# A change to a kernel

A Trainium2 kernel in raw Bass. Each change is traced through the code before it is run; then its result is given, and at the end why.

## The inputs

From the reference program:

~~~python
D_MODEL = 1024
BATCH = 1
SEQ = 512
DEPTH = 1
N_Q_HEADS = 8
N_KV_HEADS = 2
HEAD_DIM = 64
ATTN_WIDTH = N_Q_HEADS * HEAD_DIM
WINDOW = 128
BLOCK = 128
CONV_WIDTH = D_MODEL - ATTN_WIDTH
CONV_K = 3
QKV_COLS = (N_Q_HEADS + 2 * N_KV_HEADS) * HEAD_DIM
IN_COLS = QKV_COLS + 3 * CONV_WIDTH
N_EXPERTS = 32
TOP_K = 4
D_FF = D_MODEL
SWIGLU_ALPHA = 1.702
SWIGLU_LIMIT = 7.0
MOE_BLOCK = 128
EPS = 1e-5
kernel_name = "hymba_conv_swa_sink_alibi_moe"
_drawn_inputs = setup_inputs
def setup_inputs(seed: int = 0) -> dict:
    key = jax.random.key(seed)
    ks = jax.random.split(key, 16)
    f32 = jnp.float32
    nrm = lambda k, shape, scale: jax.random.normal(k, shape, f32) * scale
    return {
        'x': nrm(ks[0], (BATCH, SEQ, D_MODEL), 1.0),
        'g_mix': 1.0 + nrm(ks[1], (DEPTH, D_MODEL), 0.02),
        'w_in': nrm(ks[2], (DEPTH, D_MODEL, IN_COLS), D_MODEL ** -0.5),
        'conv_w': nrm(ks[3], (DEPTH, CONV_K, CONV_WIDTH), CONV_K ** -0.5),
        'sinks': nrm(ks[4], (DEPTH, N_Q_HEADS), 0.5),
        'g_attn_out': 1.0 + nrm(ks[5], (DEPTH, ATTN_WIDTH), 0.02),
        'g_conv_out': 1.0 + nrm(ks[6], (DEPTH, CONV_WIDTH), 0.02),
        'w_out': nrm(ks[7], (DEPTH, D_MODEL, D_MODEL), D_MODEL ** -0.5),
        'g_ffn': 1.0 + nrm(ks[8], (DEPTH, D_MODEL), 0.02),
        'w_router': nrm(ks[9], (DEPTH, D_MODEL, N_EXPERTS), D_MODEL ** -0.5),
        'b_router': nrm(ks[10], (DEPTH, N_EXPERTS), 0.01),
        'w1': nrm(ks[11], (DEPTH, N_EXPERTS, D_MODEL, 2 * D_FF), D_MODEL ** -0.5),
        'b1': nrm(ks[12], (DEPTH, N_EXPERTS, 2 * D_FF), 0.02),
        'w2': nrm(ks[13], (DEPTH, N_EXPERTS, D_FF, D_MODEL), D_FF ** -0.5),
        'b2': nrm(ks[14], (DEPTH, N_EXPERTS, D_MODEL), 0.02),
        'g_final': 1.0 + nrm(ks[15], (D_MODEL,), 0.02),
    }
def setup_inputs(seed=0):
    import zlib
    import numpy as np
    out = dict(_drawn_inputs(seed))
    spreads = {}
    factors = {'b1': 6.77, 'b2': 7.859, 'g_final': 2.865}
    for name, (base, spread) in spreads.items():
        noise = np.random.default_rng([zlib.crc32(name.encode()), seed]).standard_normal(out[name].shape)
        drawn = base * np.exp(spread * noise) if base else spread * noise
        out[name] = __import__('jax').numpy.asarray(drawn.astype(out[name].dtype))
    for name, factor in factors.items():
        out[name] = (out[name] * factor).astype(out[name].dtype)
    return out
~~~

## The kernel

This version passes the check below. Parts that the changes do not touch are left out, as marked.

~~~python
from contextlib import ExitStack
import concourse.bass as bass
from concourse import mybir
F32 = mybir.dt.float32
F32R = mybir.dt.float32r
BF16 = mybir.dt.bfloat16
I32 = mybir.dt.int32
U32 = mybir.dt.uint32
ALU = mybir.AluOpType
ACT = mybir.ActivationFunctionType
AX_X = mybir.AxisListType.X
P = 128
D = 1024
SEQ = 512
TB = SEQ // P
KT = D // P
# ... lines 17 to 24 left out
QKV_TILES = QKV // P
E = 32
TOPK = 4
FF = 1024
SLOT = 2 * FF
W2_SLOTS = 4
W2_K = KT // W2_SLOTS
PER = KT + W2_SLOTS
RING = 16
# ... lines 34 to 48 left out
QUARTER = P // 4
MANY = HALF + QUARTER
# ... lines 51 to 53 left out
OVF_W = 4
TURNS = (0, 2, 1, 3)
W_OUT_LATE = (3, 4, 5)
# ... lines 57 to 62 stand in the diff
    return (at % (HEADS // 2)) * 2 + at // (HEADS // 2)
def layer_kernel(nc, x, g_mix, w_in, conv_w, sinks, g_attn_out, g_conv_out, w_out,
                 g_ffn, w_router, b_router, w1, b1, w2, b2, g_final, out):
    ctx = ExitStack()
    with ctx:
        def sb(name, shape, dt=F32):
            return ctx.enter_context(nc.sbuf_tensor(name, shape, dt))
        def sb_r(name, shape, offset, dt=F32R):
            return nc.alloc_sbuf_tensor_at(name, shape, dt, offset=offset)
        def sem(name):
            return ctx.enter_context(nc.semaphore(name))
        h2_dram = nc.dram_tensor("h2_rows", (SEQ, D), F32).ap()
        list_dram = nc.dram_tensor("slot_list", (LIST_RANKS * E, 2), I32).ap()
        y_dram = nc.dram_tensor("expert_rows", (ROWS, D), F32).ap()
        ovf_dram = nc.dram_tensor("overflow_table", (OVF_ROWS, OVF_W), I32).ap()
        X = sb("X", [P, TB, D])
# ... lines 79 to 85 left out
        ring2 = sb("ring2", [P, W2_SLOTS * SLOT])
        ring2_r = sb_r("ring2_r", [P, W2_SLOTS * SLOT], nc.sbuf_base - W2_SLOTS * SLOT * 4)
# ... lines 88 to 96 left out
        iota_r = sb_r("iota_r", [P, P], nc.sbuf_base - KT * P * 4, F32)
        ones_row = sb_r("ones_row", [1, P], nc.sbuf_base - P * 4, F32)
        pick = sb_r("pick", [P, 2, TB, P], nc.sbuf_base - KT * P * 4 + P * 4, BF16)
# ... lines 100 to 103 left out
        bias_split = sb("bias_split", [3 * E, 2 * FF + D], BF16)
# ... lines 105 to 107 left out
        earlier = sb("earlier", [P, P], BF16)
        ones_bf = sb("ones_bf", [P, P], BF16)
# ... lines 110 to 126 left out
        logit = sb("logit", [P, 2, E])
# ... lines 128 to 130 left out
        top_x = sb("top_x", [P, TB, TOPK])
        rt_small = sb("rt_small", [P, TB, 4])
# ... lines 133 to 139 stand in the diff
        row_f = sb("row_f", [P, TB, TOPK])
        first_row = sb("first_row", [P, TB])
# ... lines 142 to 161 left out
        ps = ctx.enter_context(nc.psum_tensor("ps", [P, 8, 512], F32))
# ... lines 163 to 165 left out
        def weight_tile(m):
# ... lines 167 to 169 left out
            else:
                n, part = (m - QKV_TILES) // 3, (m - QKV_TILES) % 3
                c0 = (1, 2, 0)[part] * CW + n * P
                raw, low, at = w_conv_sb, w_lo_conv, ((n % 2) * 3 + part) * KT * P
# ... lines 174 to 176 left out
        bias_raw = ring1[0:3 * E, spare + HEADS * 2 * P:spare + HEADS * 2 * P + 2 * FF]
# ... lines 178 to 197 left out
        bias_parts = ((bias_raw, 0), (upper[0:3 * E, :], 2 * FF))
# ... lines 199 to 202 left out
        glu_c, lin_c, sig, act_v = (xnT[:, 2 * n:2 * n + 2, :].rearrange("p k t -> p (k t)") for n in range(4))
        def ring(r, n=1):
            return ring_a[:, r:r + n, :] if r < PER else ring_b[:, r - PER:r - PER + n, :]
        y_rows = ring1[:, :].rearrange("p (k t n) -> p k t n", t=TB, k=TOPK)
        X_SUM, X_STD, X_R, A_STD, C_STD, H_SUM, H_STD, H_R, F_SUM, F_STD, F_R = range(0, 11 * TB, TB)
        def width(view, big):
            return view[:, 0:HALF * KT + (QUARTER * KT if big else 0)]
        B_GLU, B_BOTH, B_LIN, B_Y, B_T = 0, 1, 2, 4, 6
        ps_glu = ps[:, B_GLU:B_BOTH + 1, :].rearrange("p b n -> p (b n)")
# ... lines 212 to 216 left out
        slot_in = [sem(f"slot_in{r}") for r in range(RING)]
        dve_step, act_step, pool_step = sem("dve_step"), sem("act_step"), sem("pool_step")
# ... lines 219 to 232 left out
        wout_hi, wout_lo, mix_hi, mix_lo = sem("wout_hi"), sem("wout_lo"), sem("mix_hi"), sem("mix_lo")
        oproj_done, x2_half, std2_ready, h2_ready = sem("oproj_done"), sem("x2_half"), sem("std2_ready"), sem("h2_ready")
# ... lines 235 to 241 stand in the diff
        slots_ready, sel_ready = sem("slots_ready"), sem("sel_ready")
        cur_copied, cur_ready = sem("cur_copied"), sem("cur_ready")
# ... lines 244 to 247 left out
        prod_ready, actv_ready, act_turned = sem("prod_ready"), sem("actv_ready"), sem("act_turned")
# ... lines 249 to 257 left out
        def w1_slot(i, k):
            return i * PER - W2_SLOTS + k if i else k
        def w2_slot(i, k):
            return (i + 1) * PER + W2_SLOTS + k if i < E - 1 else E * PER - W2_SLOTS + k
        arrived = {}
# ... lines 263 to 276 stand in the diff
            return 16 * sum(2 if BIG[i] and i >= STATIC else 1 for i in range(upto + 1))
        def scatters(parity, upto):
# ... lines 279 to 294 left out
        def _(sp):
# ... lines 296 to 329 left out
            for part, c in enumerate(W_OUT_LATE):
                sp.wait_ge(part_done, 3 * (CT - 1) + part + 1)
                load_w_out(c, wout_last if part else wout_late)
            for t in range(TB):
                sp.dma_start(X[:, t, :], x[0, t * P:(t + 1) * P, :]).then_inc(x_in[t], 16)
            def load_w1(e, k, r):
# ... lines 336 to 343 stand in the diff
                if i == 2:
                    sp.wait_ge(order_ready, 1)
                ids.append(sp.value_load(order_row[0:1, i:i + 1], min_val=0, max_val=E - 1))
                for k in range(0, KT, 2):
# ... lines 348 to 356 stand in the diff
                for n in slots:
                    e, k = divmod(n, KT)
# ... lines 359 to 364 left out
            load_first(6, 8)
            sp.wait_ge(oproj_done, 2 * TB)
# ... lines 367 to 380 stand in the diff
                for t in range(TB):
                    sp.dma_start(y_rows[:, k, t, :], y_dram_v[k][:, t, :]).then_inc(yrow_in[k][t], 16)
# ... lines 383 to 389 left out
            def load_overflow(o, i):
                e = sp.value_load(ovf_row[0:1, bass.ds(o * OVF_W, 1)], min_val=0, max_val=E - 1)
# ... lines 392 to 398 stand in the diff
                for k in range(TOPK - 1):
                    load_row(k)
# ... lines 401 to 408 left out
        def _(pe):
            mm = pe.matmul
            def turn_rows(src, bank):
                for k in range(KT):
                    ins = pe.transpose(ps[:, bank + k // 4, (k % 4) * P:(k % 4 + 1) * P],
                                       src[:, k * P:(k + 1) * P], ident[:, :])
# ... lines 415 to 419 left out
            def project(m, bank, done):
                pe.wait_ge(tile_hi, m + 1)
                _, low, high = weight_tile(m)
                for k in range(KT):
                    mm(ps[:, bank, :], high[:, k, :], xnT_hi[:, k, :], start=(k == 0), stop=False)
                if m == 0:
                    pe.wait_ge(xn_lo, 2 * TB)
                for k in range(KT):
                    mm(ps[:, bank, :], high[:, k, :], xnT_lo[:, :, k, :], start=False, stop=False)
                pe.wait_ge(tile_lo, m + 1)
                for k in range(KT):
                    ins = mm(ps[:, bank, :], low[:, k, :], xnT_hi[:, k, :], start=False, stop=(k == KT - 1))
# ... lines 432 to 441 left out
            def scores_of(n, g):
# ... lines 443 to 451 left out
                for j in range(2):
                    for odd in range(2):
                        h, half = GRP * g + 2 * j + odd, odd * HD
                        ins = mm(ps[:, 2 * g + odd, j * 2 * P + k0 * P:(j + 1) * 2 * P],
# ... lines 456 to 468 left out
            def attend(n):
# ... lines 470 to 476 left out
                for g in range(KV_HEADS):
                    for kb in range(k0, 2):
                        for odd in range(2):
                            at = odd * (HEADS // 2) + 2 * g
                            ins = mm(ps[odd * HD:(odd + 1) * HD, 6 + n % 2, 2 * g * P:2 * (g + 1) * P],
# ... lines 482 to 508 left out
            def out_parts(t, n, k):
                half, c = k // CT, k % CT
                rows, chunk = slice(t * P, (t + 1) * P), n * CT + k // 2
                return (ps[:, 2 * (t % 2) + half, :], mixT_hi[:, k, rows], (attnT_lo, convT_lo)[half][:, c, rows],
                        w_out_hi[:, W_OUT_PLACES[chunk], k % 2, :], w_out_lo[:, chunk, k % 2, :])
            def high_high(t):
                pe.wait_ge(mix_hi, t + 1)
                for k in range(KT):
# ... lines 517 to 519 left out
                    mm(bank, high, w_high, start=(k % CT == 0), stop=False)
            def low_high(t):
                pe.wait_ge(mix_lo, t + 1)
                for k in range(KT):
                    bank, _, low, w_high, _ = out_parts(t, 0, k)
                    mm(bank, low, w_high, start=False, stop=False)
            def high_low(t):
                for k in range(KT):
# ... lines 528 to 530 left out
                    ins = mm(bank, high, w_low, start=False, stop=(k % CT == CT - 1))
# ... lines 532 to 542 left out
            def out_proj(t, n, amid=None):
                if n == 0:
                    pe.wait_ge(mix_lo, t + 1)
                elif t == 0:
                    pe.wait_ge(wout_lo, KT)
                pe.wait_ge(x2_half, n * TB + t - 1)
                for k in range(KT):
# ... lines 550 to 552 left out
                    mm(bank, high, w_high, start=(k % CT == 0), stop=False)
                    mm(bank, high, w_low, start=False, stop=False)
                    ins = mm(bank, low, w_high, start=False, stop=(k % CT == CT - 1))
                ins.then_inc(oproj_done, 1)
            def group_sums():
                pe.wait_ge(osqs_ready, TB)
                pe.wait_ge(csqs_ready, 1)
                for half, src in enumerate((attn_sqs, conv_sq[:, 0, :])):
                    for t in range(TB):
                        ins = mm(ps[:, 4, half * TB + t:half * TB + t + 1], src[:, t * P:(t + 1) * P], ones_col[:, :],
                                 start=True, stop=True)
                ins.then_inc(sums_done, 1)
            def turn_h2(t):
                pe.wait_ge(h2_ready, 2 * (t + 1))
                if t == 0:
                    pe.wait_ge(gstd_ready, 1)
                else:
                    pe.wait_ge(h2T_a, t)
                    pe.wait_ge(h2T_b, t)
                turn_rows(normed[:, t % 2, :], 4).then_inc(h2_turned, 1)
            def router(t):
                pe.wait_ge(h2T_a, t + 1)
                pe.wait_ge(h2T_b, t + 1)
# ... lines 576 to 584 stand in the diff
                             start=False, stop=(k == KT - 1))
                ins.then_inc(logits_done, 1)
            def rank(t):
# ... lines 588 to 598 stand in the diff
            out_proj(2, 0)
            out_proj(3, 0)
            out_proj(0, 1)
            out_proj(1, 1)
            turn_h2(0)
# ... lines 604 to 616 stand in the diff
                for t in range(TB):
                    for part in range(2):
                        ins = mm(ps[:, 5, e:e + 1], pick[:, e, t, :], tok_value[:, t, part:part + 1],
                                 start=(t == 0 and part == 0), stop=(t == TB - 1 and part == 1))
            ins.then_inc(tok_summed, 1)
            mm(ps[0:E, 4, 0:1], chosen_cum[:, TB, :], ones_bf[:, 0:1], start=True, stop=True)
            mm(ps[0:E, 4, E:2 * E], ones_bf[:, 0:E], chosen_cum[:, TB, :], start=True, stop=True).then_inc(counts_done, 1)
            pe.wait_ge(sort_ready, 1)
            mm(ps[0:1, 5, 2 * E:3 * E], expert_no[:, :], in_place[:, :], start=True, stop=True)
            mm(ps[0:3 * E, 5, 3 * E:4 * E], ident_bf[:, :, :].rearrange("e s f -> e (s f)"), in_place[:, :], start=True, stop=True)
            mm(ps[:, 5, 4 * E:6 * E], ones_bf[0:E, :], diag[:, :, :].rearrange("e s f -> e (s f)"), start=True, stop=True).then_inc(order_done, 1)
            pe.wait_ge(nb_ready, 1)
            mm(ps[0:OVF_ROWS, 4, 6 * E:7 * E], ovf_nb16[:, :], upto[:, :], start=True, stop=True)
            mm(ps[0:OVF_ROWS, 4, 7 * E:8 * E], ovf_nb16[:, :], ident_bf[:, 0, :], start=True, stop=True).then_inc(prefix_done, 1)
# ... lines 631 to 635 left out
            def turn(src, big, done):
                for c in range(6 if big else 4):
                    ins = pe.transpose(ps[:, B_T + c // 4, c % 4 * P:(c % 4 + 1) * P], src[:, c * P:(c + 1) * P], ident[:, :])
# ... lines 639 to 641 left out
            def x_of_parts(k):
                return blockT[:, k % 4, k // 4 * HALF:(k // 4 + 1) * HALF], blockT[:, 4 + k % 2, k // 2 * QUARTER:(k // 2 + 1) * QUARTER]
            def turn_block(i):
# ... lines 645 to 647 left out
                elif i:
# ... lines 649 to 653 left out
            def turn_act_of(i):
                pe.wait_ge(actv_ready, i + 1)
                if i == E - 1:
                    pe.wait_ge(actT_ready, 2 * i)
# ... lines 658 to 663 stand in the diff
                        mm(ps[half * HALF:(half + 1) * HALF, b, :], bias_sel[:, parity, half * HALF:(half + 1) * HALF],
# ... lines 665 to 671 stand in the diff
                        r, done, value = slot(k)
                        pe.wait_ge(done, value)
                        for b, at in ((B_GLU, 0), (B_LIN, FF)):
                            for half in range(2):
                                ins = mm(ps[half * HALF:(half + 1) * HALF, b, :], x_of(k)[0], ring(r)[:, 0, at + half * 512:at + (half + 1) * 512],
                                         start=False, stop=(k == KT - 1))
# ... lines 678 to 686 stand in the diff
                    mm(ps[half * HALF:(half + 1) * HALF, bank, :], bias_sel[:, parity, half * HALF:(half + 1) * HALF],
                       bias_split[:, 2 * FF + half * 512:2 * FF + (half + 1) * 512], start=True, stop=False).then_inc(w2_begun, 1 if big else 3)
                for q in range(4 if big else 0):
                    mm(ps[q * QUARTER:(q + 1) * QUARTER, bank + 1, 0:256], bias_sel[:, parity, q * QUARTER:(q + 1) * QUARTER],
                       bias_split[:, 2 * FF + q * 256:2 * FF + (q + 1) * 256], start=True, stop=False,
                       tile_position=(0, q * QUARTER)).then_inc(w2_begun, 1)
                steps = [(s, j) for s in range(W2_SLOTS) for j in range(W2_K)]
                for at in range(0, len(steps), GROUP):
                    for s, j in steps[at:at + GROUP]:
                        r, done, value = slot(s)
                        if j == 0:
                            pe.wait_ge(done, value)
                        for half in range(2):
                            ins = mm(ps[half * HALF:(half + 1) * HALF, bank, :], actT[:, s % 2 * W2_K + j, s // 2 * HALF:(s // 2 + 1) * HALF],
                                     ring(r)[:, 0, j * D + half * 512:j * D + (half + 1) * 512], start=False, stop=((s, j) == steps[-1]))
                            if j == W2_K - 1 and not big:
                                ins.then_inc(slot_used, 3)
                    for s, j in steps[at:at + GROUP if big else at]:
                        for q in range(4):
                            ins = mm(ps[q * QUARTER:(q + 1) * QUARTER, bank + 1, 0:256], actT[:, 4 + j, s * QUARTER:(s + 1) * QUARTER],
                                     ring(slot(s)[0])[:, 0, j * D + q * 256:j * D + (q + 1) * 256], start=False, stop=((s, j) == steps[-1]),
                                     tile_position=(0, q * QUARTER))
                            if j == W2_K - 1:
# ... lines 710 to 718 left out
            def second_product(i, parity, bank):
                pe.wait_ge(actT_ready, 2 * (i + 1))
                w2_product(BIG[i], parity, lambda k: (w2_slot(i, k) % RING, *arrived[w2_slot(i, k)]), bank)
# ... lines 722 to 739 left out
            def overflow(o, i):
# ... lines 741 to 746 left out
                def slot(c):
                    return c, slot_in[spare_slot(c)], (o + 1) * 16 + landed[spare_slot(c)]
                w1_product(True, 0, slot, x_of_parts)
                pe.wait_ge(actv_ready, i + 1)
                turn(act_v, True, act_turned)
                pe.wait_ge(actT_ready, i * 2 + 2)
                w2_product(True, 0, lambda k: slot(KT + k), B_Y)
            overflow_blocks(pe, overflow_count(pe), overflow)
        @block.vector
        def _(dve):
            v = nc.vector
            chain = [0]
            def then(ins):
                chain[0] += 1
                ins.then_inc(dve_step, 1)
                dve.wait_ge(dve_step, chain[0])
            def norm(src, dst, gain, std_col, r_col, done):
                then(v.reciprocal(stat[:, r_col:r_col + 1], stat[:, std_col:std_col + 1]))
                return v.scalar_tensor_tensor(out=dst, in0=src, scalar=stat[:, r_col:r_col + 1], in1=gain,
# ... lines 766 to 770 left out
            def low_xn(t):
                for b in range(2):
                    dve.wait_ge(xn_hi, 2 * t + b + 1)
                    half = slice(4 * b, 4 * b + 4)
# ... lines 775 to 777 left out
            then(v.memset(chosen_cum[:, 0, :], 0.0))
# ... lines 779 to 787 left out
            def bias_rest(part):
                raw, at = bias_parts[part]
                cols = slice(at, at + raw.shape[1])
                dve.wait_ge(bias_hi, part + 1)
                v.tensor_tensor(bias_split[E:2 * E, cols], raw[E:2 * E, :], bias_split[E:2 * E, cols], ALU.subtract)
                v.tensor_tensor(raw[2 * E:3 * E, :], raw[2 * E:3 * E, :], bias_split[2 * E:3 * E, cols], ALU.subtract).then_inc(bias_res, 1)
            def bias_low(part):
                raw, at = bias_parts[part]
                cols = slice(at, at + raw.shape[1])
                dve.wait_ge(bias_mid, part + 1)
                v.tensor_tensor(bias_split[2 * E:3 * E, cols], raw[2 * E:3 * E, :], bias_split[2 * E:3 * E, cols], ALU.subtract).then_inc(biases_ready, 1)
# ... lines 799 to 822 left out
            def biased_scores(n, g):
# ... lines 824 to 831 left out
                else:
                    for odd in range(2):
                        at = slice(odd * GRP + 2 * g, odd * GRP + 2 * g + 2)
# ... lines 835 to 842 left out
            def low_mix(t):
                dve.wait_ge(mix_hi, t + 1)
                rows = slice(t * P, (t + 1) * P)
# ... lines 846 to 849 left out
            for n in range(TB):
# ... lines 851 to 862 left out
                if n < TB - 1:
                    for part in range(3):
                        low_tile(QKV_TILES + 3 * (n + 1) + part)
# ... lines 866 to 908 left out
            def residual(t, n):
# ... lines 910 to 914 left out
                v.scalar_tensor_tensor(out=xt, in0=ps[:, 2 * (t % 2) + 1, :], scalar=r_group[:, 1, t:t + 1],
                                       in1=xt, op0=ALU.mult, op1=ALU.add).then_inc(x2_half, 1)
            def second_norm(t):
                dve.wait_ge(std2_ready, t + 1)
                if t >= 2:
                    dve.wait_ge(h2_turned, t - 1)
                    dve.wait_ge(h2_stored, 16 * t)
                then(v.reciprocal(stat[:, H_R + t:H_R + t + 1], stat[:, H_STD + t:H_STD + t + 1]))
                by_pair = normed[:, t % 2, :].rearrange("p (s j q) -> p j s q", j=2, q=P)
                for j in range(2):
                    src, gain = (at.rearrange("p (s q j) -> p j s q", j=2, q=P)[:, j, :, :] for at in (X[:, t, :], gain_ffn[:, :]))
                    v.scalar_tensor_tensor(out=by_pair[:, j, :, :], in0=src, scalar=stat[:, H_R + t:H_R + t + 1], in1=gain,
                                           op0=ALU.mult, op1=ALU.mult).then_inc(h2_ready, 1)
            def turned_h2(t):
                dve.wait_ge(h2_turned, t + 1)
                v.tensor_copy(xnT[:, 4:8, t * P:(t + 1) * P],
                              ps[:, 5, :].rearrange("p (k t) -> p k t", k=4)).then_inc(h2T_b, 1)
# ... lines 932 to 938 stand in the diff
                then(v.tensor_copy(top_e[:, t, :], top8_i[:, b, 0:TOPK]))
                then(v.tensor_tensor(onehot[:, t, :, :], iota_e[:, :].unsqueeze(1).to_broadcast([P, TOPK, E]),
                                     top_e[:, t, :].unsqueeze(2).to_broadcast([P, TOPK, E]), ALU.is_equal))
                with nc.allow_low_precision(reason="sums of zeros and ones, at most 4"):
                    then(v.tensor_reduce(chosen[:, t, :], onehot[:, t, :, :].rearrange("p k e -> p e k"), AX_X, ALU.add))
                    v.tensor_tensor(chosen_cum[:, t + 1, :], chosen_cum[:, t, :], chosen[:, t, :], ALU.add).then_inc(chosen_ready, 1)
            def gates(t):
# ... lines 946 to 960 stand in the diff
            low_w_out(4)
            low_w_out(5)
# ... lines 963 to 967 left out
            second_norm(0)
            residual(1, 1)
# ... lines 970 to 995 stand in the diff
            then(v.scalar_tensor_tensor(out=ovf_m[:, 0, :], in0=ps[0:E, 4, E:2 * E], scalar=float(E), in1=key_bonus[:, :], op0=ALU.mult, op1=ALU.add))
            then(v.scalar_tensor_tensor(out=col[KEY], in0=ps[0:E, 4, 0:1], scalar=float(E), in1=own_bonus[:, :], op0=ALU.mult, op1=ALU.add))
            then(v.tensor_scalar(ovf_m[:, 1, :], ovf_m[:, 0, :], col[KEY], None, ALU.is_gt))
            then(v.tensor_reduce(col[RANK], ovf_m[:, 1, :], AX_X, ALU.add))
            then(v.tensor_scalar(in_place[:, :], place_rank[:, :], col[RANK], None, ALU.is_equal))
# ... lines 1001 to 1007 left out
            then(v.scalar_tensor_tensor(out=col[COUNT], in0=col[SMALL], scalar=float(QUARTER), in1=col[COUNT], op0=ALU.mult, op1=ALU.add))
            then(v.tensor_scalar(col[BLOCKS], col[COUNT], float(MANY), None, ALU.is_gt))
            for n in range(2, -(-(SEQ + QUARTER) // MANY)):
# ... lines 1011 to 1021 left out
            def list_entries():
                by_place = where[:, 0:E].unsqueeze(1)
                eighths, quarters, moved, moved_q = (picked.rearrange("p t k e -> p (t k e)")[:, n * TB * E:(n + 1) * TB * E].rearrange("p (t e) -> p t e", t=TB) for n in range(4))
                then(v.tensor_copy(moved.bitcast(I32), ranks[:, :, :]))
# ... lines 1026 to 1029 left out
                v.scalar_tensor_tensor(out=eighths, in0=moved, scalar=-9.0, in1=ranks[:, :, :], op0=ALU.mult, op1=ALU.add)
                then(v.tensor_scalar(quarters, ranks[:, :, :], 7.0, float(HALF - 16), ALU.mult, ALU.add))
                v.scalar_tensor_tensor(out=moved, in0=ranks[:, :, :], scalar=float(HALF), in1=eighths, op0=ALU.is_lt, op1=ALU.mult)
                then(v.scalar_tensor_tensor(out=moved_q, in0=moved_q, scalar=-31.0, in1=quarters, op0=ALU.mult, op1=ALU.add))
                then(v.scalar_tensor_tensor(out=eighths, in0=ranks[:, :, :], scalar=float(HALF), in1=moved_q, op0=ALU.is_ge, op1=ALU.mult))
                then(v.scalar_tensor_tensor(out=quarters, in0=ranks[:, :, :], scalar=float(MANY), in1=eighths, op0=ALU.is_lt, op1=ALU.mult))
                then(v.scalar_tensor_tensor(out=moved, in0=moved, scalar=7.0, in1=ranks[:, :, :], op0=ALU.mult, op1=ALU.add))
                then(v.tensor_tensor(ranks[:, :, :], moved, quarters, ALU.add))
                then(v.scalar_tensor_tensor(out=ranks[:, :, :], in0=ranks[:, :, :], scalar=float(E), in1=by_place.to_broadcast([P, TB, E]),
                                            op0=ALU.mult, op1=ALU.add))
                then(v.tensor_tensor(picked[:, :, :, :], onehot[:, :, :, :], ranks[:, :, :].unsqueeze(2).to_broadcast([P, TB, TOPK, E]), ALU.mult))
# ... lines 1041 to 1048 left out
                v.tensor_tensor(entry[:, :, :, 0:1].rearrange("p t k w -> p t (k w)"), row_f[:, :, :], first_row[:, :].unsqueeze(2).to_broadcast([P, TB, TOPK]),
                                ALU.add).then_inc(entries_ready, 1)
            def overflow_table():
# ... lines 1052 to 1058 left out
                then(v.tensor_scalar(m[:, 0, :], iota_e[0:OVF_ROWS, :], f[:, 0:1], None, ALU.is_equal))
# ... lines 1060 to 1064 left out
                then(v.scalar_tensor_tensor(out=f[:, 1:2], in0=f[:, 5:6], scalar=-float(QUARTER), in1=f[:, 1:2], op0=ALU.mult, op1=ALU.add))
# ... lines 1066 to 1068 left out
            def clamped(i, big, used):
                dve.wait_ge(slot_used, used)
                v.tensor_scalar(width(glu_c, big), width(ps_glu, big), LIMIT, None, ALU.min).then_inc(glu_ready, 1)
                if not (isinstance(i, int) and i == 0):
                    dve.wait_ge(actv_ready, i)
                if big:
                    v.tensor_scalar(lin_c[:, 512:768], ps[:, B_BOTH, 256:512], LIMIT, -LIMIT, ALU.min, ALU.max)
                v.tensor_scalar(lin_c[:, 0:512], ps[:, B_LIN, :], LIMIT, -LIMIT, ALU.min, ALU.max).then_inc(lin_ready, 1)
            def product(i, big):
                dve.wait_ge(glu_ready, i + 1)
                dve.wait_ge(lin_ready, i + 1)
                v.scalar_tensor_tensor(out=width(lin_c, big), in0=width(lin_c, big), scalar=1.0, in1=width(glu_c, big),
                                       op0=ALU.add, op1=ALU.mult).then_inc(prod_ready, 1)
            def activated(i, big):
                dve.wait_ge(prod_ready, i + 1)
# ... lines 1084 to 1092 stand in the diff
            def elementwise(i, _parity):
                clamped(i, BIG[i], USES * (w1_slot(i, KT - 1) + 1))
# ... lines 1095 to 1135 left out
        def _(act):
            a = nc.scalar
            chain = [0]
            def then(ins):
                chain[0] += 1
                ins.then_inc(act_step, 1)
                act.wait_ge(act_step, chain[0])
            def row_std(src, junk, n, total, col, done):
                then(a.activation(junk, src, ACT.Square, accum_out=stat[:, total:total + 1]))
# ... lines 1145 to 1147 left out
            def high_tile(m):
                if m == 0:
                    act.wait_ge(qkv_in, 16 * KT // 2)
                elif 2 <= m < QKV_TILES:
                    act.wait_ge(proj_done, m - 1)
                elif m == QKV_TILES:
                    act.wait_ge(conv_in, 16 * KT)
                    act.wait_ge(proj_done, QKV_TILES)
                elif m >= QKV_TILES + 6:
# ... lines 1157 to 1174 left out
            def bias_high(part):
                raw, at = bias_parts[part]
                act.wait_ge((bias1_in, bias2_in)[part], 48)
                a.activation(bias_split[:, at:at + raw.shape[1]], raw, ACT.Copy).then_inc(bias_hi, 1)
            def bias_middle(part):
                raw, at = bias_parts[part]
                act.wait_ge(bias_res, part + 1)
                a.activation(bias_split[2 * E:3 * E, at:at + raw.shape[1]], raw[2 * E:3 * E, :], ACT.Copy).then_inc(bias_mid, 1)
# ... lines 1183 to 1199 left out
            for part in range(3):
                high_tile(QKV_TILES + part)
# ... lines 1202 to 1208 left out
            def high_w_out(order):
# ... lines 1210 to 1212 left out
                elif order == 2:
                    act.wait_ge(scores_read, 2 * TB)
                elif order == 3:
                    act.wait_ge(wout_late, 16)
                elif order == 4:
                    act.wait_ge(part_done, 3 * CT)
                elif order == 6:
# ... lines 1220 to 1222 left out
            def high_mix(t):
                act.wait_ge(o_ready, t + 1)
                act.wait_ge(convT_ready, CT)
                rows = slice(t * P, (t + 1) * P)
                a.activation(mixT_hi[:, 0:CT, rows], attnT[:, :, rows], ACT.Copy)
                a.activation(mixT_hi[:, CT:KT, rows], convT[:, :, rows], ACT.Copy).then_inc(mix_hi, 1)
            for n in range(TB):
                k0 = 0 if n else 1
                if n < TB - 1:
                    for part in range(3):
                        high_tile(QKV_TILES + 3 * (n + 1) + part)
# ... lines 1234 to 1268 left out
            def turned_h2(t):
                act.wait_ge(h2_turned, t + 1)
                a.activation(xnT[:, 0:4, t * P:(t + 1) * P], ps[:, 4, :].rearrange("p (k t) -> p k t", k=4),
                             ACT.Copy).then_inc(h2T_a, 1)
            def gate_exp(t):
                act.wait_ge(negtop_ready, t + 1)
                a.activation(top_x[:, t, :], top8[:, t, 0:TOPK], ACT.Exp, bias=rt_small[:, t, 0:1],
                             accum_out=rt_small[:, t, 1:2]).then_inc(gexp_ready, 1)
            def squares_h2(t):
                act.wait_ge(x2_half, TB + t + 1)
# ... lines 1279 to 1284 left out
            store_h2(0)
            squares_h2(1)
# ... lines 1287 to 1302 stand in the diff
                    a.activation(out[:, 4:6, :], ps[:, B_T + 1, 0:2 * P].rearrange("p (c t) -> p c t", c=2), ACT.Copy).then_inc(done, 1)
            def turned_rows(i, big):
# ... lines 1305 to 1308 left out
                else:
                    turned(blockT, big, rows_ready)
            def turned_act(i, big):
                act.wait_ge(act_turned, i + 1)
                turned(actT, big, actT_ready)
            def sigmoid(i, big):
                act.wait_ge(glu_ready, i + 1)
                if not (isinstance(i, int) and i == 0):
                    act.wait_ge(actv_ready, i)
                a.activation(width(sig, big), width(glu_c, big), ACT.Sigmoid, scale=ALPHA).then_inc(sig_ready, 1)
            def gated(big, parity, bank, gates):
                if big:
                    a.activation(gated_y[:, parity, 512:768], ps[:, bank + 1, 0:256], ACT.Copy, scale=gates[:, QUARTERS, 1:2].bitcast(F32))
                a.activation(gated_y[:, parity, 0:512], ps[:, bank, :], ACT.Copy, scale=gates[:, HALVES, 1:2].bitcast(F32)).then_inc(y_ready, 1)
            def result(i, parity, bank):
                act.wait_ge(slot_used, USES * (w2_slot(i, W2_SLOTS - 1) + 1))
                if i == 0:
                    act.wait_ge(slots_ready, 1)
                elif i >= 2:
# ... lines 1328 to 1359 left out
        def _(pool):
            g = nc.gpsimd
            chain = [0]
            def then(ins):
                chain[0] += 1
                ins.then_inc(pool_step, 1)
                pool.wait_ge(pool_step, chain[0])
            def keep_unless_zero(view, base, pattern, mult, fill):
                return g.affine_select(out=view, in_=view, compare_op=ALU.not_equal, fill=fill, base=base,
# ... lines 1369 to 1371 left out
            g.memset(ones_bf[:, :], 1.0)
            g.memset(earlier[:, :], 1.0)
# ... lines 1374 to 1391 left out
            then(g.affine_select(out=earlier[:, :], in_=earlier[:, :], compare_op=ALU.is_gt, fill=0.0, base=0,
# ... lines 1393 to 1407 left out
            for q in range(3, 0, -1):
                then(g.affine_select(out=quarter_col[:, :], in_=quarter_col[:, :], compare_op=ALU.is_ge, fill=q - 1.0, base=-q * QUARTER,
# ... lines 1410 to 1421 left out
            def select(parity, place):
                g.tensor_copy(bias_sel[:, parity, :], expert_sel[:, place].to_broadcast([3 * E, P])).then_inc(cur_ready, 1)
            for b in range(2):
                select(b, slice(b, b + 1))
# ... lines 1426 to 1436 left out
            g.iota(iota_r[:, MANY:P], [[1, P - MANY]], base=MANY - 1024, channel_multiplier=0, allow_small_or_imprecise_dtypes=True)
            g.iota(iota_r[:, HALF:MANY].rearrange("p (a b) -> p a b", b=8), [[1, 4], [4, 8]], base=HALF - 1024, channel_multiplier=0, allow_small_or_imprecise_dtypes=True)
            g.iota(iota_r[:, 0:HALF].rearrange("p (a b) -> p a b", b=8), [[1, 8], [8, 8]], base=-1024, channel_multiplier=0, allow_small_or_imprecise_dtypes=True).then_inc(consts_ready, 1)
# ... lines 1440 to 1449 left out
            def fetch_parts(lists, big, done):
                g.indirect_dma_start(gathered[:, 0:512], None, h2_halves, bass.IndirectOffsetOnAxis(lists[:, HALVES, 0:1], 0),
                                     bounds_check=last_half_token, oob_is_err=False).then_inc(done, 16)
                if big:
# ... lines 1454 to 1475 left out
            pool.wait_ge(entries_ready, TB + 1)
# ... lines 1477 to 1484 left out
            for q in range(4):
                g.dma_start(in_sbuf[q * QUARTER:(q + 1) * QUARTER, QUARTERS, :], list_rows[HALF:MANY, :]).then_inc(slots_in, 16)
# ... lines 1487 to 1494 left out
            def move(i, parity):
# ... lines 1496 to 1500 left out
                if 0 < i < E - 1:
                    pool.wait_ge(w2_begun, USES * i)
                    select(1 - parity, slice(i + 1, i + 2))
# ... lines 1504 to 1513 left out
            def overflow(o, i):
                base = pool.value_load(ovf_row[0:1, bass.ds(o * OVF_W + 1, 1)], min_val=0, max_val=LIST_RANKS - MANY)
                place = pool.value_load(ovf_row[0:1, bass.ds(o * OVF_W + 3, 1)], min_val=0, max_val=E - 1)
                own = list_dram.rearrange("(r e) w -> r e w", e=E)[:, bass.ds(place, 1), :].rearrange("r e w -> r (e w)")
                for h in range(2):
                    g.dma_start(cur_slot[h * HALF:(h + 1) * HALF, HALVES, :], own[bass.ds(base, HALF), :]).then_inc(cur_copied, 16)
                for q in range(4):
                    g.dma_start(cur_slot[q * QUARTER:(q + 1) * QUARTER, QUARTERS, :], own[bass.ds(base + HALF, QUARTER), :]).then_inc(cur_copied, 16)
# ... lines 1522 to 1528 left out
                select(0, bass.ds(place, 1))
# ... lines 1530 to 1540 left out
_INS = ["x", "g_mix", "w_in", "conv_w", "sinks", "g_attn_out", "g_conv_out", "w_out",
        "g_ffn", "w_router", "b_router", "w1", "b1", "w2", "b2", "g_final"]
# ... lines 1543 to 1557 left out
~~~

## The check

Each version is built for the chip and then run in the instruction-level simulator with its race detector on. The run must end, and the outputs must be finite and agree with the reference within bounds. A version can fail by a data race, a semaphore race, a deadlock, NaN or inf, wrong values, a read of memory that it has not written, or a refusal by the build. The simulator fills memory that was never written with NaN and refuses most reads of bytes that still belong to an earlier tile.

## Change 1, to the kernel above

~~~diff
--- before.py
+++ after.py
@@ -57,6 +57,7 @@
 W_OUT_EARLY = tuple(c for c in range(KT) if c not in W_OUT_LATE)
 W_OUT_ORDER = (0, 1, 2, 3, 6, 7, 4, 5)
 W_OUT_PLACES = (6, 7, 4, 5, 0, 1, 2, 3)
+LOGIT_BANKS = (6, 0)
 def head_place(h):
     return (h % 2) * (HEADS // 2) + h // 2
 def place_head(at):
@@ -133,7 +134,7 @@
         chosen = sb("chosen", [P, TB, E], BF16)
         chosen_cum = sb("chosen_cum", [P, TB + 1, E], BF16)
         ranks = sb("ranks", [P, TB, E])
-        own_rank = sb("own_rank", [P, 2])
+        own_rank = sb("own_rank", [P, TB, 2])
         tok_value = sb("tok_value", [P, TB, 2], BF16)
         tok_static = sb("tok_static", [P, 2], I32)
         where = sb("where", [P, 2 * E])
@@ -235,7 +236,7 @@
         h2_turned, h2_stored, tokens_ready = sem("h2_turned"), sem("h2_stored"), sem("tokens_ready")
         h2T_a, h2T_b = sem("h2T_a"), sem("h2T_b")
         logits_done, negtop_ready, gexp_ready = sem("logits_done"), sem("negtop_ready"), sem("gexp_ready")
-        chosen_ready, rank_done, placed, entries_ready = sem("chosen_ready"), sem("rank_done"), sem("placed"), sem("entries_ready")
+        chosen_ready, rank_done, entries_ready = sem("chosen_ready"), sem("rank_done"), sem("entries_ready")
         pick_ready, tok_summed, sort_ready, order_done, order_ready = sem("pick_ready"), sem("tok_summed"), sem("sort_ready"), sem("order_done"), sem("order_ready")
         counts_done, nb_ready, prefix_done, ovf_ready, ovf_in = sem("counts_done"), sem("nb_ready"), sem("prefix_done"), sem("ovf_ready"), sem("ovf_in")
         list_written, slots_in, tok_ready = sem("list_written"), sem("slots_in"), sem("tok_ready")
@@ -263,14 +264,14 @@
         landed = [0] * RING
         for i in range(E + 1):
             firsts = [(w1_slot(i, k), 2) for k in range(0, KT, 2)] if i < E else []
-            firsts += [(w2_slot(i - 1, k), 1) for k in range(W2_SLOTS)] if i else []
+            firsts += [(w2_slot(i - 1, k), 2) for k in range(0, W2_SLOTS, 2)] if i else []
             for n, width_n in firsts:
                 landed[n % RING] += 16
                 for m in range(n, n + width_n):
                     arrived[m] = slot_in[n % RING], landed[n % RING]
         assert sorted(arrived) == list(range(E * PER))
         def spare_slot(c):
-            return c - c % 2 if c < KT else c
+            return c - c % 2
         def bigs(i):
             return sum(BIG[:i])
         def fetches(upto):
@@ -336,8 +337,8 @@
                 src = w1[0, e].rearrange("(s p j) n -> p s (j n)", p=P, j=2)
                 sp.dma_start(ring(r, 2).rearrange("p j n -> p (j n)"), src[:, k // 2, :]).then_inc(slot_in[r], 16)
             def load_w2(e, k, r):
-                src = w2[0, e].rearrange("(s p k) n -> p s (k n)", p=P, k=W2_K)
-                sp.dma_start(ring(r)[:, 0, :], src[:, k, :]).then_inc(slot_in[r], 16)
+                src = w2[0, e].rearrange("(s p j) n -> p s (j n)", p=P, j=2 * W2_K)
+                sp.dma_start(ring(r, 2).rearrange("p j n -> p (j n)"), src[:, k // 2, :]).then_inc(slot_in[r], 16)
             def wait_free(n):
                 sp.wait_ge(slot_used, USES * (n - RING + 1))
             def load(i, _parity):
@@ -348,9 +349,9 @@
                     n = w1_slot(i, k)
                     wait_free(n + 1)
                     load_w1(ids[i], k, n % RING)
-                for k in range(W2_SLOTS):
+                for k in range(0, W2_SLOTS, 2):
                     n = w2_slot(i - 1, k)
-                    wait_free(n)
+                    wait_free(n + 1)
                     load_w2(ids[i - 1], k, n % RING)
             ids = [0, 1]
             def load_first(*slots):
@@ -367,14 +368,14 @@
             load_first(4, 10)
             sp.wait_ge(rows_in, fetches(0))
             load_first(12)
-            for k in range(W2_SLOTS):
-                wait_free(w2_slot(0, k))
+            for k in range(0, W2_SLOTS, 2):
+                wait_free(w2_slot(0, k) + 1)
                 load_w2(0, k, w2_slot(0, k) % RING)
             for i in range(2, E):
                 load(i, i % 2)
-            for k in range(W2_SLOTS):
+            for k in range(0, W2_SLOTS, 2):
                 n = w2_slot(E - 1, k)
-                wait_free(n)
+                wait_free(n + 1)
                 load_w2(ids[E - 1], k, n % RING)
             y_dram_v = y_dram.rearrange("(t p k) n -> k p t n", p=P, k=TOPK)
             def load_row(k):
@@ -392,7 +393,7 @@
                 sp.wait_ge(slot_used, (o + E) * (PER * USES))
                 for k in range(0, KT, 2):
                     load_w1(e, k, k)
-                for k in range(W2_SLOTS):
+                for k in range(0, W2_SLOTS, 2):
                     load_w2(e, k, KT + k)
             def finish_overflow():
                 sp.wait_ge(all_scattered, 1)
@@ -576,9 +577,11 @@
                 if t == 0:
                     pe.wait_ge(small_in, 16 * 8)
                     pe.wait_ge(consts_ready, 3)
-                elif t >= 2:
+                elif t == 1:
+                    pe.wait_ge(x2_half, 2 * TB - 1)
+                else:
                     pe.wait_ge(chosen_ready, t - 1)
-                logits = ps[:, 6, t % 2 * E:(t % 2 + 1) * E]
+                logits = ps[:, LOGIT_BANKS[t % 2], 0:E]
                 mm(logits, ones_row[:, :], b_rt[:, :], start=True, stop=False)
                 for k in range(KT):
                     ins = mm(logits, xnT[:, k, t * P:(t + 1) * P], w_rt[:, k, :],
@@ -588,11 +591,12 @@
                 pe.wait_ge(chosen_ready, t + 1)
                 if t == 0:
                     pe.wait_ge(consts_ready, 2)
-                else:
-                    pe.wait_ge(placed, t)
-                ins = mm(ps[:, 7, 0:E], earlier[:, :], chosen[:, t, :], start=True, stop=(t == 0))
+                if t == 2:
+                    pe.wait_ge(pick_ready, 2 * t)
+                own = ps[:, 7, t * E:(t + 1) * E]
+                ins = mm(own, earlier[:, :], chosen[:, t, :], start=True, stop=(t == 0))
                 if t:
-                    ins = mm(ps[:, 7, 0:E], ones_bf[:, :], chosen_cum[:, t, :], start=False, stop=True)
+                    ins = mm(own, ones_bf[:, :], chosen_cum[:, t, :], start=False, stop=True)
                 ins.then_inc(rank_done, 1)
             attend(TB - 1)
             out_first()
@@ -604,13 +608,13 @@
             out_proj(2, 1, lambda: router(0))
             turn_h2(1)
             out_proj(3, 1, lambda: router(1))
+            turn_h2(2)
+            router(2)
             rank(0)
-            turn_h2(2)
             rank(1)
-            router(2)
             turn_h2(3)
+            router(3)
             rank(2)
-            router(3)
             rank(3)
             pe.wait_ge(pick_ready, 2 * TB)
             for e in range(2):
@@ -658,6 +662,9 @@
                 else:
                     pe.wait_ge(rows_ready, 2 * (i + 2))
                 turn(act_v, BIG[i], act_turned)
+            def quarter_cols(view, q):
+                cols = view.rearrange("p (g s n j) -> p g s n j", g=2, s=2, j=2 * W2_K)
+                return cols[:, :, q // 2, :, q % 2 * W2_K:(q % 2 + 1) * W2_K]
             def w1_product(big, parity, slot, x_of):
                 for b, at in ((B_GLU, 0), (B_LIN, FF)):
                     for half in range(2):
@@ -665,7 +672,7 @@
                            bias_split[:, at + half * 512:at + (half + 1) * 512], start=True, stop=False)
                 for q in range(4 if big else 0):
                     mm(ps[q * QUARTER:(q + 1) * QUARTER, B_BOTH, :], bias_sel[:, parity, q * QUARTER:(q + 1) * QUARTER],
-                       bias_split[:, 0:2 * FF].rearrange("p (g n) -> p g n", g=2)[:, :, q * 256:(q + 1) * 256],
+                       quarter_cols(bias_split[:, 0:2 * FF], q),
                        start=True, stop=False, tile_position=(0, q * QUARTER))
                 for k0 in range(0, KT, GROUP):
                     for k in range(k0, k0 + GROUP):
@@ -678,9 +685,9 @@
                                 if b == B_LIN and not big:
                                     ins.then_inc(slot_used, 3)
                     for k in range(k0, k0 + GROUP if big else k0):
-                        w = ring(slot(k)[0])[:, 0, :].rearrange("p (g n) -> p g n", g=2)
+                        w = ring(slot(k)[0])[:, 0, :]
                         for q in range(4):
-                            mm(ps[q * QUARTER:(q + 1) * QUARTER, B_BOTH, :], x_of(k)[1], w[:, :, q * 256:(q + 1) * 256],
+                            mm(ps[q * QUARTER:(q + 1) * QUARTER, B_BOTH, :], x_of(k)[1], quarter_cols(w, q),
                                start=False, stop=(k == KT - 1), tile_position=(0, q * QUARTER)).then_inc(slot_used, 1 + q // 2)
             def w2_product(big, parity, slot, bank):
                 for half in range(2):
@@ -932,7 +939,7 @@
             def select(t):
                 b = t % 2
                 dve.wait_ge(logits_done, t + 1)
-                then(v.tensor_copy(logit[:, b, :], ps[:, 6, b * E:(b + 1) * E]))
+                then(v.tensor_copy(logit[:, b, :], ps[:, LOGIT_BANKS[b], 0:E]))
                 then(v.max(top8[:, t, :], logit[:, b, :]))
                 v.tensor_scalar(rt_small[:, t, 0:1], top8[:, t, 0:1], -1.0, None, ALU.mult).then_inc(negtop_ready, 1)
                 then(v.max_index(top8_i[:, b, :], top8[:, t, :], logit[:, b, :]))
@@ -946,15 +953,17 @@
                 dve.wait_ge(gexp_ready, t + 1)
                 then(v.reciprocal(rt_small[:, t, 2:3], rt_small[:, t, 1:2]))
                 v.tensor_scalar(entry[:, t, :, 1:2].bitcast(F32), top_x[:, t, :].unsqueeze(2), rt_small[:, t, 2:3], None, ALU.mult).then_inc(entries_ready, 1)
-            def place(t):
-                dve.wait_ge(rank_done, t + 1)
-                if t == 0:
+            def place(first, end):
+                dve.wait_ge(rank_done, end)
+                if first == 0:
                     dve.wait_ge(consts_ready, 3)
-                then(v.scalar_tensor_tensor(out=own_rank[:, :], in0=chosen[:, t, 0:2], scalar=-1024.0, in1=ps[:, 7, 0:2],
+                tiles = slice(first, end)
+                then(v.scalar_tensor_tensor(out=own_rank[:, tiles, :], in0=chosen[:, tiles, 0:2], scalar=-1024.0,
+                                            in1=ps[:, 7, 0:TB * E].rearrange("p (t e) -> p t e", t=TB)[:, tiles, 0:2],
                                             op0=ALU.mult, op1=ALU.add))
-                for e in range(2):
-                    v.tensor_scalar(pick[:, e, t, :], iota_r[:, :], own_rank[:, e:e + 1], None, ALU.is_equal).then_inc(pick_ready, 1)
-                v.tensor_copy(ranks[:, t, :], ps[:, 7, 0:E]).then_inc(placed, 1)
+                for t in range(first, end):
+                    for e in range(2):
+                        v.tensor_scalar(pick[:, e, t, :], iota_r[:, :], own_rank[:, t, e:e + 1], None, ALU.is_equal).then_inc(pick_ready, 1)
             residual(0, 0)
             residual(1, 0)
             low_mix(3)
@@ -970,26 +979,23 @@
             turned_h2(0)
             second_norm(1)
             residual(2, 1)
+            turned_h2(1)
+            second_norm(2)
             select(0)
-            second_norm(2)
-            turned_h2(1)
+            select(1)
             residual(3, 1)
             turned_h2(2)
             second_norm(3)
-            select(1)
-            place(0)
-            place(1)
+            place(0, 2)
+            turned_h2(3)
             select(2)
-            turned_h2(3)
-            place(2)
-            gates(0)
-            gates(1)
-            gates(2)
             select(3)
-            place(3)
-            gates(3)
+            place(2, 4)
             dve.wait_ge(tok_summed, 1)
             v.tensor_scalar(tok_static[:, :], ps[:, 5, 0:2], 16384.0, None, ALU.add).then_inc(tok_ready, 1)
+            then(v.tensor_copy(ranks[:, :, :].rearrange("p t e -> p (t e)"), ps[:, 7, 0:TB * E]))
+            for t in range(TB):
+                gates(t)
             COUNT, KEY, RANK, PLACE, SMALL, MORE, BLOCKS = range(7)
             col = [sort_f[:, n:n + 1] for n in range(7)]
             dve.wait_ge(counts_done, 1)
@@ -1084,9 +1090,11 @@
                 dve.wait_ge(sig_ready, i + 1)
                 if not (isinstance(i, int) and i == 0):
                     dve.wait_ge(act_turned, i)
-                turned, a_in, b_in = width(act_v, big), width(lin_c, big), width(sig, big)
-                v.tensor_tensor(turned.rearrange("p (s k q) -> p s q k", k=W2_K, q=P), a_in.rearrange("p (s q k) -> p s q k", k=W2_K, q=P),
-                                b_in.rearrange("p (s q k) -> p s q k", k=W2_K, q=P), ALU.mult).then_inc(actv_ready, 1)
+                for part, n in ((slice(512, 768), W2_K), (slice(0, 512), 2 * W2_K))[0 if big else 1:]:
+                    turned, a_in, b_in = (view[:, part] for view in (act_v, lin_c, sig))
+                    ins = v.tensor_tensor(turned.rearrange("p (k q) -> p q k", k=n), a_in.rearrange("p (q k) -> p q k", k=n),
+                                          b_in.rearrange("p (q k) -> p q k", k=n), ALU.mult)
+                ins.then_inc(actv_ready, 1)
             def list_tokens():
                 dve.wait_ge(slots_in, 16 * 6)
                 v.tensor_scalar(slots[:, 2:4, :, 0:1], slots[:, 0:2, :, 0:1], 2, None, ALU.logical_shift_right).then_inc(tokens_ready, 1)
@@ -1287,16 +1295,14 @@
             turned_h2(0)
             store_h2(1)
             squares_h2(2)
+            turned_h2(1)
             store_h2(2)
-            turned_h2(1)
+            turned_h2(2)
             squares_h2(3)
-            turned_h2(2)
             store_h2(3)
-            gate_exp(0)
-            gate_exp(1)
             turned_h2(3)
-            gate_exp(2)
-            gate_exp(3)
+            for t in range(TB):
+                gate_exp(t)
             def turned(out, big, done):
                 a.activation(out[:, 0:4, :], ps[:, B_T, :].rearrange("p (c t) -> p c t", c=4), ACT.Copy).then_inc(done, 1 if big else 2)
                 if big:
~~~

### Trace

1. The diff, hunk by hunk.
- `LOGIT_BANKS = (6, 0)`: odd logits move to PSUM bank 0.
- `own_rank` becomes `[P, TB, 2]`; semaphore `placed` is removed.
- `firsts`, `spare_slot`, `load_w2` and the four w2 load loops: w2 arrives in pairs of ring slots, with `wait_free(n + 1)`.
- `router`: new wait `x2_half >= 2*TB-1` at t = 1; logits in bank 6 or 0, columns 0:E.
- `rank`: output in bank 7, columns `t*E:(t+1)*E`; the `placed` wait becomes `pick_ready >= 4` at t = 2.
- PE order: turn_h2(2), router(2), rank(0), rank(1), turn_h2(3), router(3), rank(2), rank(3).
- `quarter_cols`: a four-dimensional moving operand for the `B_BOTH` matmuls.
- DVE: `select` reads the new banks; `place(first, end)` takes two tiles; `ranks` is copied once; gates move later; `activated` gets a new permutation.
- ACT: reordered `turned_h2`, `squares_h2`, `gate_exp`.

2. Ring pairs. PER = 12, RING = 16. `w2_slot(0, 0) = 16`, ring slot 0; k = 2 gives 18, slot 2. `w2_slot(5, 0) = 76`, slot 12; 78, slot 14. `w2_slot(31, 0) = 384-4 = 380`, slot 12; 382, slot 14. Every start is even, so no pair straddles `ring_a`/`ring_b` at 12 or wraps at 16. `wait_free(17)` waits for `USES*2`, which frees slots 0 and 1. `arrived[m]` maps both slots of a pair to the even semaphore, and `spare_slot(9) = 8` matches `load_w2(e, 0, KT)`.

3. w2 layout. With j = 4, pair s, partition p holds rows 512s+4p+jj. Slot index s' and step j give jj = (s'%2)*2+j. `actT[:, s % 2 * W2_K + j, s // 2 * HALF:...]` takes chunk jj, half s'//2. `activated` writes `act_v` column jj*128+q from `lin_c` column q*4+jj of half h, ff index 512h+4q+jj. These agree. For the quarters, `actT[:, 4 + j, s*QUARTER:...]` needs ff 512(s//2)+4p+(s%2)*2+j. `quarter_cols` selects s = q//2, all 128 n, j in (q%2)*2+{0,1}, so column (n, j) of each g; the slice 512:768 with k = 2 sends it to j*128+n. The mapping holds.

4. Is the `quarter_cols` operand legal? After indexing it is partition plus [g: step 1024, 2], [n: step 4, 128], [j: step 1, 2], 512 elements, one bank's width. The Trainium skill page "SBUF — State Buffer" describes operands as a 4-D layout of step and count pairs; three free dims fit, and all stay inside the 2048-element row. The `tensor_tensor` views in `activated` have two free dims, all SBUF, on DVE.

5. Bank 0 for logits. `out_parts` uses banks `2*(t%2)+half`: t = 2 uses 0 and 1. `router(1)` is issued inside `out_proj(3, 1)`, which accumulates in banks 2 and 3, so its `start=True` clears no open group. The last reader of bank 0 is `residual(2, 1)`, the seventh `x2_half` increment, and the wait is 7. The printed increment sits on the read of bank 1; the read of bank 0 lies in left-out lines before it on the same engine. `router(3)` waits `chosen_ready >= 2`, after select(1)'s copy closed by `then`. `router(2)` waits `chosen_ready >= 1` before rewriting bank 6.

6. Does the new wait deadlock? `router(1)` also needs `h2T_b >= 2`. DVE runs `residual(2, 1)` (needs out_proj(2, 1), earlier on PE), then `turned_h2(1)` (needs turn_h2(1), earlier). ACT runs `squares_h2(2)` on `x2_half >= 7`, then `turned_h2(1)`. All precede. DVE `second_norm(2)` needs `h2_stored >= 32` from store_h2(1), which ACT issues earlier. select(0) and select(1) follow, and router(1) is already free.

7. Later trips. `turn_h2(2)` needs `h2_ready >= 6` (second_norm(2)). `router(2)` needs `h2T_b >= 3`: DVE `residual(3, 1)`, then `turned_h2(2)`; ACT `turned_h2(2)` now precedes `squares_h2(3)`. `second_norm(3)` needs `std2_ready >= 4`, from `squares_h2(3)` on `x2_half >= 8`, and `h2_stored >= 48` from store_h2(2). `place(0, 2)` needs `rank_done >= 2`; rank(0) and rank(1) need only `chosen_ready >= 2`. `turn_h2(3)` needs `h2_ready >= 8`, given before place. DVE `turned_h2(3)`, select(2), select(3) follow; router(3) needs `h2T_b >= 4`, given before select(3). rank(2) needs `chosen_ready >= 3` and `pick_ready >= 4`, rank(3) `chosen_ready >= 4`. `place(2, 4)` then passes. `gate_exp` needs only `negtop_ready`. No cycle forms.

8. Bank 7 against DVE. rank(0) and rank(1) write columns 0:64; DVE reads only after `rank_done >= 2`. That read is closed by `then` before the four picks, and rank(2) waits `pick_ready >= 4`. `place(2, 4)` waits `rank_done >= 4`. No overlap within routing. Each `start=True` clears bits of the whole bank, but the PSUM page of the Trainium skill ("PSUM — Partial Sum Buffer") states that data stays; each rank group is finished before the next begins, so columns 0:128 hold all four results.

9. The `placed` wait is gone, and the `ranks` copy now reads bank 7 after `tok_ready` is incremented. Which PE write reaches bank 7 next? `B_T + 1 = 7`, in `turn_lines`, chunks 4 to 7, columns 0:384, covering 0:128. On PE `turn_block(0)` comes after `pe.wait_ge(sort_ready, 1)` and `pe.wait_ge(nb_ready, 1)`. The sort on DVE (`in_place`, `col[BLOCKS]`) is issued after the copy, whose `then` waits for completion. `in_place` is read right after the `sort_ready` wait, so that increment comes from the sort; the increment line is left out. The copy is ordered before any turn.

10. Banks 4 and 5. `tok_summed` writes bank 5 after `pick_ready >= 8`, which follows DVE `turned_h2(3)`. `counts_done` writes bank 4, last read by ACT `turned_h2(3)`; router(3) waits `h2T_a >= 4` earlier on PE. Bank 5 order matmuls wait `sort_ready`; the `tok_static` read precedes the `then` chain on DVE. `chosen_cum[:, TB]` is covered by rank(3)'s `chosen_ready >= 4`.

11. Does select overwrite `logit[:, b]` or `top8_i[:, b]` early? select(2) reuses b = 0; every reader in select(0) is closed by `then`. `top8`, `top_x`, `rt_small` are indexed by t. `own_rank` tiles 0:2 and 2:4 are disjoint, each written before its picks. `entries_ready` still counts TB gates plus one, and gates still precede `list_entries`.

12. `activated` now issues two instructions with the increment on the last; they write disjoint columns on an in-order DVE queue, as `clamped` requires too, and both follow the `act_turned >= i` wait. The `own_rank` growth is 24 bytes per partition; `sb_r` offsets on `nc.sbuf_base` are taken before it is allocated.

13. Weighing. The layouts agree, no cycle appears, and each new PSUM access has a wait. The riskiest new access is router(1)'s write to bank 0, closed by `pe.wait_ge(x2_half, 2 * TB - 1)`; next is the late bank 7 copy, closed through `sort_ready`. Residual risk lies in the builder's handling of the strided moving operand. The forecast is a pass.

Verdict before the run: it passes the check (chance of passing: 77 in 100).

### Result

The version passed the check. It also gave the right result on a Trainium2 chip.

## Why change 1 passed

A near version failed with a data race:

~~~text
PsumBankConflict: PSUM bank conflict (core 0): PE WRITE(ps) and the earlier DVE READ(ps) both use PSUM bank 6, partitions 0-31, and nothing orders them: the earlier instruction is DVE instruction #167 and engine PE is only synchronized with DVE instructions through #163.
Prior Instruction I-7280 : DVE TensorCopy wait:S[logits_done]>=1 out=[dt.float32@logit_set:[[64, 128], [1, 32]]] in=[dt.float32@ps_set+3072:[[4096, 128], [1, 32]]]  update:S[dve_step]++1
[cut]
~~~

From that version to this one:

~~~diff
--- before.py
+++ after.py
@@ -58,4 +58,5 @@
 W_OUT_ORDER = (0, 1, 2, 3, 6, 7, 4, 5)
 W_OUT_PLACES = (6, 7, 4, 5, 0, 1, 2, 3)
+LOGIT_BANKS = (6, 0)
 def head_place(h):
     return (h % 2) * (HEADS // 2) + h // 2
@@ -577,7 +578,9 @@
                     pe.wait_ge(small_in, 16 * 8)
                     pe.wait_ge(consts_ready, 3)
-                elif t >= 2:
+                elif t == 1:
+                    pe.wait_ge(x2_half, 2 * TB - 1)
+                else:
                     pe.wait_ge(chosen_ready, t - 1)
-                logits = ps[:, 6, t % 2 * E:(t % 2 + 1) * E]
+                logits = ps[:, LOGIT_BANKS[t % 2], 0:E]
                 mm(logits, ones_row[:, :], b_rt[:, :], start=True, stop=False)
                 for k in range(KT):
@@ -589,4 +592,6 @@
                 if t == 0:
                     pe.wait_ge(consts_ready, 2)
+                if t == 2:
+                    pe.wait_ge(pick_ready, 2 * t)
                 own = ps[:, 7, t * E:(t + 1) * E]
                 ins = mm(own, earlier[:, :], chosen[:, t, :], start=True, stop=(t == 0))
@@ -935,5 +940,5 @@
                 b = t % 2
                 dve.wait_ge(logits_done, t + 1)
-                then(v.tensor_copy(logit[:, b, :], ps[:, 6, b * E:(b + 1) * E]))
+                then(v.tensor_copy(logit[:, b, :], ps[:, LOGIT_BANKS[b], 0:E]))
                 then(v.max(top8[:, t, :], logit[:, b, :]))
                 v.tensor_scalar(rt_small[:, t, 0:1], top8[:, t, 0:1], -1.0, None, ALU.mult).then_inc(negtop_ready, 1)
~~~

The tightest place is PSUM sharing between PE and DVE in the routing stage. The reorder puts DVE's `turned_h2(1)` ahead of `select(0)`. In the passing kernel before the change, `select(0)` came first, so `router(1)`'s wait `h2T_b >= 2` ordered its write to bank 6 after the copy of the first logits. After the reorder that wait covers nothing of `select(0)`.

The near version kept both logit halves in bank 6. Its message names the reader: the `TensorCopy` waiting on `logits_done >= 1`, at offset 3072 = 6 × 512, which is `select(0)` reading bank 6, columns 0:32. The writer's line is cut from the message, but the numbers fix it as `router(1)`, at columns 32:64. The three instructions of `second_norm(2)` stand between DVE's `turned_h2(1)` and the copy at #167, so #163 is `turned_h2(1)`, the source of `h2T_b >= 2`. `router(2)` already waited on `chosen_ready >= 1`. The deciding rule is in the message and in the Trainium skill page "PSUM — Partial Sum Buffer": two engines on one bank and quadrant collide even at disjoint columns, and the page reports an error status and wrong reads on trn2.

`LOGIT_BANKS = (6, 0)` moves odd logits to bank 0. `pe.wait_ge(x2_half, 2 * TB - 1)` holds `router(1)` until the seventh increment, from `residual(2, 1)`, the last reader of banks 0 and 1. `router(2)` rewrites bank 6 only after `chosen_ready >= 1`, which follows the copy closed by `then`. The diff also adds `pe.wait_ge(pick_ready, 2 * t)` to `rank(2)`; that wait concerns bank 7, which the message does not name.

The trace in hindsight. Two inexact statements did not affect the verdict: in step 7, `rank(0)` also waits on `consts_ready >= 2`, and in step 12, `activated` issues two instructions only when `big` is true, and one otherwise. Step 5 decided it by closing bank 0 with `x2_half >= 7` and bank 6 with `chosen_ready >= 1`; it did not say that the reorder had removed the old protection of bank 6, which the near version's message shows. Steps 5 (the bank 0 read in `residual`), 6 and 7 (the body of `store_h2`), 9 (the `sort_ready` increment, the place of `turn_block(0)`) and 12 (the order of allocation against `sb_r`) rested on left-out lines. The result settles the doubt of steps 4 and 13: the build accepts the strided `quarter_cols` operand, and the chip gave the right result.

To carry over. When a change reorders an engine's instruction stream in raw Bass, recheck every PSUM bank that PE writes while that engine reads it, since a wait on a neighbouring instruction may have been the only ordering. Between two engines, disjoint columns of one bank and quadrant still need either an ordering, such as a wait, or separate banks or quadrants.
